# A change to a kernel

A Trainium2 kernel in raw Bass. Each change is traced through the code before it is run; then its result is given, and at the end why.

## The inputs

From the reference program:

~~~python
D_MODEL = 1024
BATCH = 1
SEQ = 512
DEPTH = 2
HEAD_DIM = 64
N_HEADS = D_MODEL // HEAD_DIM
BRANCH_WIDTH = N_HEADS * HEAD_DIM
N_MIXERS = 2
DILATED_PAIRS = ((128, 1), (512, 4), (2048, 16))
N_DIL_GROUPS = len(DILATED_PAIRS)
T5_BUCKETS = 32
T5_MAX_DISTANCE = 1024
GRID_W = 64
NA_ROWS = 8
NA_COLS = 16
NA_COL_BLOCK = 16
NA_SLAB = NA_COL_BLOCK + NA_COLS
RMS_EPS = 1e-6
NEG_INF = -1e30
N_A_LAYERS = (DEPTH + N_MIXERS - 1) // N_MIXERS
N_B_LAYERS = DEPTH // N_MIXERS
A_IN_COLS = N_DIL_GROUPS * 3 * BRANCH_WIDTH + BRANCH_WIDTH
B_IN_COLS = 4 * BRANCH_WIDTH
DEPTH_2 = 1
RWKV_HEADS = 8
RWKV_HEAD_DIM = 64
RWKV_WIDTH = RWKV_HEADS * RWKV_HEAD_DIM
DECAY_LORA = 64
ICLR_LORA = 64
GN_EPS = 64e-5
ATT_HEADS = 8
ATT_HEAD_DIM = 64
ATT_WIDTH = ATT_HEADS * ATT_HEAD_DIM
KV_LATENT = 128
IDX_HEADS = 8
IDX_HEAD_DIM = 64
TOPK_MAX = 256
Q_BLOCK = 128
NUM_BUCKETS = 32
MAX_DISTANCE = 128
NORM_EPS = 1e-6
N_SHIFT = 3 * RWKV_WIDTH + DECAY_LORA + ICLR_LORA
def setup_inputs(seed=0):
    out = dict(first_inputs(seed))
    for name, value in second_inputs(seed + 1).items():
        if name != "x":
            out[name + "_2"] = value
    return out
def setup_inputs(seed=0):
    import zlib
    import numpy as np
    out = dict(_drawn_inputs(seed))
    spreads = {}
    factors = {'norm_gain': 8.0,
     'a_q_gain': 8.0,
     'a_k_gain': 8.0,
     't5_bias': 8.0,
     'b_q_gain': 8.0,
     'b_k_gain': 8.0,
     'b_rpb': 7.016,
     'ada_b_2': 5.012,
     'norm_g_2': 4.584,
     'w2_2': 7.31,
     'a0_2': 2.811,
     'k_k_2': 49.984,
     'k_a_2': 4.95,
     'lnx_g_2': 64.0,
     'lnx_b_2': 200.0,
     'kv_norm_g_2': 24.944,
     'w_uk_2': 3.067,
     'rel_bias_2': 42.914,
     'w0_2': 3.783}
    for name, (base, spread) in spreads.items():
        noise = np.random.default_rng([zlib.crc32(name.encode()), seed]).standard_normal(out[name].shape)
        drawn = base * np.exp(spread * noise) if base else spread * noise
        out[name] = __import__('jax').numpy.asarray(drawn.astype(out[name].dtype))
    for name, factor in factors.items():
        out[name] = (out[name] * factor).astype(out[name].dtype)
    return out
~~~

## The kernel

This version passes the check below. Parts that the changes do not touch are left out, as marked.

~~~python
from contextlib import ExitStack
import numpy as np
import concourse.bass as bass
from concourse import mybir
F32 = mybir.dt.float32
F32R = mybir.dt.float32r
ALU = mybir.AluOpType
ACT = mybir.ActivationFunctionType
P = 128
SEQ = 512
D = 1024
KT = D // P
HEADS = 16
HD = 64
PAIRS = HEADS // 2
# ... lines 16 to 18 left out
RING = 3
PRE = 2
# ... lines 21 to 34 left out
CH = 64
LINE = 16
NCH = SEQ // CH
# ... lines 38 to 107 left out
    T.held = []
    nc.all_engine_barrier()
def col(tile, k):
    return tile[:, k:k + 1]
def stage_in(nc, T, I, next_src):
    with ExitStack() as ctx:
        sb = lambda n, s: ctx.enter_context(nc.sbuf_tensor(n, s, F32))
        sem = lambda n: T.sem(n)
        ps_t = ctx.enter_context(nc.psum_tensor("si_turn", [P, 4, 512], F32))
        ps_rows = ctx.enter_context(nc.psum_tensor("si_rows", [P, 2, 512], F32))
        ps_ss = ctx.enter_context(nc.psum_tensor("si_ss", [P, 512], F32))
# ... lines 119 to 129 left out
        s_sq, s_ss, s_ln, s_eps = sem("si_sq"), sem("si_ss"), sem("si_ln"), sem("si_eps")
        sq = sb("si_sq_x", [P, KT, SEQ])
# ... lines 132 to 141 left out
        with nc.Block() as block:
# ... lines 143 to 211 left out
            def _(act):
# ... lines 213 to 230 left out
                nc.scalar.activation(T.wh[:, 0, :, :], raw[:, 0, :, :], ACT.Copy).then_inc(s_wh[0], 1)
                act.wait_ge(s_ss, 1)
                act.wait_ge(s_eps, 1)
                nc.scalar.activation(T.rn[:, :], ps_ss[:, :], ACT.Ln, scale=1.0 / D, bias=T.eps[:, 0:1]).then_inc(s_ln, 1)
                act.wait_ge(s_ln, 1)
                nc.scalar.activation(T.rn[:, :], T.rn[:, :], ACT.Exp, scale=-0.5).then_inc(s_ln, 1)
                act.wait_ge(s_ng, 48)
            @block.vector
            def _(dve):
                nc.vector.memset(T.eps[:, 0:1], EPS).then_inc(s_eps, 1)
                for k in range(KT):
                    dve.wait_ge(s_turn, k + 1)
                    nc.vector.tensor_copy(T.X0[:, k, :], ps_t[:, k % 4, :]).then_inc(s_kept, 1)
                    if k % 2:
                        dve.wait_ge(s_sq, k + 1)
                        nc.vector.tensor_tensor(sq[:, k - 1, :], sq[:, k - 1, :], sq[:, k, :], ALU.add).then_inc(s_add, 1)
                dve.wait_ge(s_w[1], 16)
                nc.vector.tensor_copy(T.wh[:, 1, :, :], raw[:, 1, :, :]).then_inc(s_wh[1], 1)
                for j in (1, 0):
                    dve.wait_ge(s_wh[j], 1)
                    nc.vector.tensor_tensor(T.wl[:, j, :, :], raw[:, j, :, :], T.wh[:, j, :, :], ALU.subtract).then_inc(s_wl, 1)
def add_square(nc, dve, T, sq, squared, added, k):
# ... lines 253 to 255 left out
    nc.vector.tensor_tensor(T.rn[:, :], T.rn[:, :], sq[:, k % 2, :], ALU.add).then_inc(added, 1)
def idle_products(nc, T, out, count):
    for _ in range(count):
        nc.tensor.matmul(out, T.pair_ones_r, T.pair_ones_r, start=True, stop=True)
# ... lines 260 to 266 left out
def first_two(pe, nc, outs, high, low, T, s_hh, s_low, done):
    matmul = nc.tensor.matmul
    idle_products(nc, T, outs[0][:, 0:P], 10)
    for k in range(KT):
        pe.wait_ge(s_hh, k + 1)
        for out, wh, wl in zip(outs, high, low):
            matmul(out, wl[:, k, :], T.HH[:, k, :], start=(k == 0), stop=False)
            matmul(out, wh[:, k, :], T.HH[:, k, :], start=False, stop=False)
    for k in range(KT):
        pe.wait_ge(s_low, k + 1)
        for out, wh in zip(outs, high):
# ... lines 278 to 283 stand in the diff
    GATE = NQK
    UNITS = NQK + 1 + (2 if L.turn_v else 4)
    NR = NQK + (2 if L.turn_v else 1)
    VB = 0 if L.turn_v else G
# ... lines 288 to 291 left out
    STEPS = PAIRS * ROWS
# ... lines 293 to 296 left out
    X, Y, HH, HL = L.x, L.y, T.HH, T.HL
    N_RING = NR * PAIRS + KT
    order = [("ring", n) for n in range(PRE, RING)]
    feed = {}
    for p in range(PAIRS):
        for u in range(UNITS):
            now = []
            if u < NR and NR * p + u + RING < N_RING:
                now.append(("ring", NR * p + u + RING))
# ... lines 306 to 308 left out
            order += now
    first_free = len(order)
    first_out = PRE + len([b for b in order if b[0] == "ring"])
    order += [("ring", n) for n in range(first_out, N_RING)]
    order += [("next", j) for j in range(PRE)]
    place = {b: n for n, b in enumerate(order)}
    slot0 = T.slot0
    T.slot0 = (slot0 + N_RING) % RING
# ... lines 317 to 319 left out
    def wait_slot_free(eng, b):
        if b[0] == "v":
            if b[1]:
                eng.wait_ge(s_proj, UNITS * b[1])
        elif b[0] == "next":
            eng.wait_ge(s_op, KT - RING + b[1] + 1)
        elif b[1] >= RING:
            p, u = divmod(b[1] - RING, NR)
            if p < PAIRS:
                eng.wait_ge(s_proj, UNITS * p + u + 1)
            else:
                eng.wait_ge(s_op, b[1] - RING - NR * PAIRS + 1)
    def slot_of(b):
        if b[0] == "v":
            return RING + b[2]
        return (slot0 + b[1] + (N_RING if b[0] == "next" else 0)) % RING
# ... lines 336 to 350 left out
    with ExitStack() as ctx:
        sb = lambda n, s: ctx.enter_context(nc.sbuf_tensor(f"{name}_{n}", s, F32))
        pb = lambda n, s: ctx.enter_context(nc.psum_tensor(f"{name}_{n}", s, F32))
        rb = lambda n, s: ctx.enter_context(nc.sbuf_tensor(f"{name}_{n}", s, F32R))
        sem = lambda n: T.sem(f"{name}_{n}")
        raw = sb("w_raw", [P, RAW, KT, P])
        wh, wl = T.wh, T.wl
# ... lines 358 to 362 left out
        sq = sb("sq", [P, 2, SEQ])
        sqh, sql = rb("sq_high", [P, SEQ]), rb("sq_low", [P, SEQ])
        gtmp = sq[:, 0, :]
        rn = sb("rn", [P, SEQ])
        bias = sb("bias", [P, L.bias_heads, L.bias_cols])
# ... lines 368 to 371 left out
        ngain = T.norm_gain[:, L.index, :]
# ... lines 373 to 377 left out
        if L.masked:
# ... lines 379 to 383 left out
            ada_w = sb("ada_w", [P, ADA_SLOTS, D])
            ada_sum = sb("ada_sum", [P, 3, D])
# ... lines 386 to 393 left out
        ps_ss = pb("ss", [P, 512])
        bank_of = lambda n: L.head_banks[n] if n < UNITS else n % 2
        proj_bank = lambda n: ps_s[:, bank_of(n) - 2, :] if bank_of(n) >= 2 else ps_proj[:, bank_of(n), :]
# ... lines 397 to 401 left out
        s_hh, s_yh = sem("h_high"), sem("y_high")
        s_yl = sem("y_low")
        s_bias = [sem(f"bias{i}") for i in range(L.bias_heads)]
        s_bm = sem("bias_masked")
        s_nsq, s_nss, s_nln, s_nr, s_ht = sem("nsq"), sem("nss"), sem("nln"), sem("nr"), sem("ht")
        s_low = sem("h_low")
        s_g, s_acc = sem("gains_ready"), sem("squares_added")
        s_proj, s_pf = sem("projected"), sem("proj_free")
        s_sq, s_ss, s_ln, s_r = sem("squared"), sem("sum_sq"), sem("ln"), sem("r")
# ... lines 411 to 413 left out
        s_S, s_l1, s_l2 = sem("scores_ready"), sem("peak_a"), sem("logits_ready")
        s_exp = sem("probs_ready")
        s_Ta, s_Tb, s_pa, s_pbk = sem("turned_a"), sem("turned_b"), sem("pt_a"), sem("pt_b")
# ... lines 417 to 422 stand in the diff
        def _(sp):
            def load(n):
                sp.dma_start(raw[:, n % RAW, :, :], block_src(order[n])).then_inc(s_w[n % RAW], 16)
# ... lines 426 to 436 left out
            for n in range(RAW, len(order)):
# ... lines 438 to 440 left out
        def _(pe):
            def sum_squares(p, u):
                n = NQK * p + u
# ... lines 444 to 449 stand in the diff
                n = UNITS * p + u
                if bank_of(n) in [bank_of(m) for m in range(n)]:
                    pe.wait_ge(s_pf, bank_user(n) + 1)
                out = proj_bank(n)
                if u < NR:
                    b = ("ring", NR * p + u)
# ... lines 456 to 461 stand in the diff
                            sum_squares(p, u - 1)
                        if p == 0 and (u, k) in L.squares_at:
                            sum_squares(0, L.squares_at.index((u, k)))
# ... lines 465 to 470 left out
                else:
# ... lines 472 to 475 left out
                    for k in range(KT):
                        mm = split_product(nc, out[:, 0:VW].rearrange("p (g n) -> p g n", g=G),
                                           HH[:, k, cs], HL[:, k, cs], wvh[:, :, k, :], wvl[:, :, k, :], k == 0,
                                           k == KT - 1)
                mm.then_inc(s_proj, 1)
# ... lines 481 to 531 left out
            def out_product(m, k):
                b = ("ring", NR * PAIRS + m)
                i = slot_of(b)
                if k == 0:
# ... lines 536 to 538 left out
                    if m >= 2:
                        pe.wait_ge(s_xn, m - 1)
                if m < EARLY:
                    pe.wait_ge(s_yl, k + 1)
                mm = split_product(nc, ps_proj[:, m % 2, :], wh[:, i, k, :], wl[:, i, k, :], HH[:, k, :], HL[:, k, :],
# ... lines 544 to 549 left out
            def modulate(n):
                if n == 0:
                    pe.wait_ge(s_as, MODS)
                mm = nc.tensor.matmul(ps_mod[:, n:n + 1], ada_sum[:, n // KT, n % KT * P:(n % KT + 1) * P],
# ... lines 554 to 562 stand in the diff
                for t in range(STEPS + 1):
                    p, r = divmod(t, ROWS)
                    if t < STEPS:
                        scores(t)
# ... lines 567 to 607 left out
            pe.wait_ge(s_ln, NQK * PAIRS)
            pe.wait_ge(s_acc, KT - 2)
            nc.tensor.matmul(ps_ss[:, :], T.ones, T.rn[:, :], start=True, stop=False)
            pe.wait_ge(s_nsq, KT)
            nc.tensor.matmul(ps_ss[:, :], T.ones, sq[:, (KT - 1) % 2, :], start=False, stop=True).then_inc(s_nss, 1)
            idle_products(nc, T, ps_proj[:, 0, :][:, 0:P], 20)
        @block.scalar
        def _(act):
            def load_bias(head):
                act.dma_start((raw_bias if L.masked else bias)[:, head % L.bias_heads, :], L.bias_ap(head))\
                    .then_inc(s_bias[head % L.bias_heads], 16)
            def split_high(b):
                n = place[b]
# ... lines 621 to 631 stand in the diff
            def inv_norm(p, u):
                n = NQK * p + u
                act.wait_ge(s_ss, n + 1)
                if n:
                    act.wait_ge(s_pf, UNITS * p + u if u else UNITS * (p - 1) + NQK)
                nc.scalar.activation(rn[:, :], ps_ss[:, :], ACT.Ln, scale=1.0 / HD, bias=T.eps[:, 0:1]).then_inc(s_ln, 1)
                act.wait_ge(s_ln, n + 1)
# ... lines 639 to 644 stand in the diff
                        act.wait_ge(s_sql, n - 1)
                    if p and u == 0:
                        act.wait_ge(s_pf, UNITS * (p - 1) + GATE + 1)
                    nc.scalar.activation(sq[:, u % 2, :], proj_bank(UNITS * p + u), ACT.Square).then_inc(s_sq, 1)
# ... lines 649 to 651 left out
                    nc.scalar.activation(sqh[:, :], sq[:, u % 2, :], ACT.Copy).then_inc(s_sqh, 1)
                if u == GATE:
# ... lines 654 to 656 left out
                    nc.scalar.activation(gtmp, proj_bank(UNITS * p + u), ACT.Exp, scale=-1.0).then_inc(s_ge, 1)
                    if L.masked:
                        act.wait_ge(s_ge, p + 1)
                        nc.scalar.activation(gtmp, gtmp, ACT.Ln, bias=T.ones[:, 0:1]).then_inc(s_gl, 1)
                        act.wait_ge(s_gl, p + 1)
                        nc.scalar.activation(gtmp, gtmp, ACT.Exp, scale=-1.0).then_inc(s_gs, 1)
                for b in feed[p, u]:
                    split_high(b)
            def exps(t, h):
# ... lines 666 to 673 left out
                nc.scalar.activation(into[:, h, 0:n], logits[:, h, 0:n], ACT.Exp, scale=-1.0,
                                     bias=col(peak, 2 * h + 1), accum_out=col(total, h)).then_inc(s_exp, 1)
                if r == L.bias_at and 2 * p + h + L.bias_heads < HEADS:
                    load_bias(2 * p + h + L.bias_heads)
            def y_high(k):
                act.wait_ge(s_y, 4 * (k + 1))
                if k == 0:
                    act.wait_ge(s_proj, UNITS * PAIRS)
                nc.scalar.activation(HH[:, k, :], Y[:, k, :], ACT.Copy).then_inc(s_yh, 1)
            def act_normal(t, h):
# ... lines 684 to 688 left out
                nc.scalar.activation(probs[:, h, 0:n], raw_probs[:, h, 0:n], ACT.Copy, scale=col(inv, h)).then_inc(s_pn, 1)
# ... lines 690 to 754 left out
            for m in range(KT):
# ... lines 756 to 762 left out
                nc.scalar.activation(sq[:, m % 2, :] if m else T.rn[:, :], L.x_out[:, m, :], ACT.Square).then_inc(s_nsq, 1)
            act.wait_ge(s_nss, 1)
            nc.scalar.activation(T.rn[:, :], ps_ss[:, :], ACT.Ln, scale=1.0 / D, bias=T.eps[:, 0:1]).then_inc(s_nln, 1)
            act.wait_ge(s_nln, 1)
            nc.scalar.activation(T.rn[:, :], T.rn[:, :], ACT.Exp, scale=-0.5).then_inc(s_nr, 1)
        @block.gpsimd
        def _(pool):
            def split_low(b):
                n = place[b]
                pool.wait_ge(s_wh, n + 1)
                nc.gpsimd.tensor_tensor(low(slot_of(b)), raw[:, n % RAW, :, :], high(slot_of(b)),
                                        ALU.subtract).then_inc(s_wl, 1)
            def mask(head):
# ... lines 776 to 779 left out
                for c0, w, r0, m0 in L.mask_plan:
                    nc.gpsimd.tensor_tensor(bias[:, head % L.bias_heads, c0:c0 + w], raw_bias[:, head % L.bias_heads, r0:r0 + w],
                                            T.band[:, m0:m0 + w], ALU.add).then_inc(s_bm, 1)
            for b in order[:RING - PRE]:
                split_low(b)
            def after_unit(p, u):
                if u < NQK:
                    n = NQK * p + u
                    pool.wait_ge(s_sqh, n + 1)
                    nc.gpsimd.tensor_tensor(sql[:, :], sq[:, u % 2, :], sqh[:, :], ALU.subtract).then_inc(s_sql, 1)
# ... lines 790 to 804 left out
            for k in range(KT):
                pool.wait_ge(s_yh, k + 1)
                nc.gpsimd.tensor_tensor(HL[:, k, :], Y[:, k, :], HH[:, k, :], ALU.subtract).then_inc(s_yl, 1)
            for b in order[first_free:]:
# ... lines 809 to 820 stand in the diff
            dve.wait_ge(s_g, G)
            def take(p, u):
                n = UNITS * p + u
                src = proj_bank(n)
                d = p % 2
                if u < NQK:
                    dve.wait_ge(s_r, NQK * p + u + 1)
                    if u % 2 == 0:
                        out = qk[:, d, u, :].rearrange("p (r j) -> p r j", j=P)[:, :, ::-1]
                        v = lambda x: x.rearrange("p (r j) -> p r j", j=P)
                        nc.vector.scalar_tensor_tensor(out=out, in0=v(src), scalar=col(gains, u), in1=v(rn[:, :]),
                                                       op0=ALU.mult, op1=ALU.mult).then_inc(s_pf, 1)
                    else:
                        nc.vector.scalar_tensor_tensor(out=qk[:, d, u, :], in0=src, scalar=col(gains, u), in1=rn[:, :],
                                                       op0=ALU.mult, op1=ALU.mult).then_inc(s_pf, 1)
                elif u == GATE:
                    if L.masked:
                        dve.wait_ge(s_gs, p + 1)
                    else:
                        dve.wait_ge(s_ge, p + 1)
                        nc.vector.tensor_scalar(gtmp, gtmp, 1.0, None, ALU.add).then_inc(s_gs, 1)
# ... lines 842 to 845 left out
                elif L.turn_v:
                    dve.wait_ge(s_proj, n + 1)
                    out = vfm[:, :] if u == GATE + 1 else vt[:, d, :, :].rearrange("p c n -> p (c n)")
                    nc.vector.tensor_copy(out, src).then_inc(s_pf, 1)
                else:
                    dve.wait_ge(s_proj, n + 1)
# ... lines 852 to 983 left out
def dilated_attention(nc, T, I, L):
    NQK, GATE, V0, VT = 6, 6, 7, 12
    UNITS, NR, VB, RAW = 13, 8, 2, 3
    EARLY, ROWS = 5, 4
    STEPS = PAIRS * ROWS
    VW = 3 * P
    WIN, BIAS = 256, 6 * P
# ... lines 991 to 998 left out
    X, Y, HH, HL = T.X0, T.Y, T.HH, T.HL
# ... lines 1000 to 1013 left out
    order = [("ring", n) for n in range(PRE, RING)]
# ... lines 1015 to 1031 left out
    T.slot0 = (slot0 + ring_no(N_RING)) % RING
# ... lines 1033 to 1038 left out
        elif b[1] in IN_V:
# ... lines 1040 to 1046 left out
    def slot_of(b):
        if b[0] == "v":
            return RING + b[2]
        if b[0] == "ring" and b[1] in IN_V:
            return RING + IN_V.index(b[1])
        return (slot0 + (ring_no(N_RING) + b[1] if b[0] == "next" else ring_no(b[1]))) % RING
# ... lines 1053 to 1075 left out
    with ExitStack() as ctx:
        sb = lambda n, s: ctx.enter_context(nc.sbuf_tensor(f"a_{n}", s, F32))
        pb = lambda n, s: ctx.enter_context(nc.psum_tensor(f"a_{n}", s, F32))
        rb = lambda n, s: ctx.enter_context(nc.sbuf_tensor(f"a_{n}", s, F32R))
        sem = lambda n: T.sem(f"a_{n}")
        raw = sb("w_raw", [P, RAW, KT, P])
        wh, wl = T.wh, T.wl
# ... lines 1083 to 1087 left out
        sq = sb("sq", [P, 2, SEQ])
        sqh, sql = rb("sq_high", [P, SEQ]), rb("sq_low", [P, SEQ])
        gtmp = sq[:, 0, :]
        rn = sb("rn", [P, SEQ])
        bias = sb("bias", [P, 2, BIAS])
# ... lines 1093 to 1098 left out
        ngain = T.norm_gain[:, 0, :]
# ... lines 1100 to 1104 left out
        ps_ss = pb("ss", [P, 512])
        bank_of = lambda n: HEAD_BANKS[n] if n < UNITS else n % 2
        banks = [ps_proj[:, 0, :], ps_proj[:, 1, :], ps_s[:, 0, :], ps_s[:, 1, :], ps_pt[:, 0, :], ps_pt[:, 1, :], ps_o[:, :]]
        proj_bank = lambda n: banks[bank_of(n)]
        out_bank = lambda m: banks[m % 6]
# ... lines 1110 to 1113 left out
        s_hh, s_yh, s_yl, s_ht, s_low = sem("h_high"), sem("y_high"), sem("y_low"), sem("ht"), sem("h_low")
        s_bias, s_neg = [sem(f"bias{h}") for h in range(2)], sem("bias_edges")
        s_nsq, s_nss, s_nln, s_nr = sem("nsq"), sem("nss"), sem("nln"), sem("nr")
        s_g, s_acc = sem("gains_ready"), sem("squares_added")
        s_proj, s_pf = sem("projected"), sem("proj_free")
        s_sq, s_ss, s_ln, s_r = sem("squared"), sem("sum_sq"), sem("ln"), sem("r")
        s_sqh, s_sql = sem("sq_high"), sem("sq_low")
        s_ge, s_gl, s_gs = sem("gate_exp"), sem("gate_ln"), sem("gate_step")
        s_S, s_l2, s_exp = sem("scores_ready"), sem("logits_ready"), sem("exps_ready")
        s_swap, s_chain, s_ew = sem("stats_swapped"), sem("share_step"), sem("weights_exp")
        s_pn = sem("probs_normal")
# ... lines 1125 to 1130 stand in the diff
        def _(sp):
            def load(n):
                sp.dma_start(raw[:, n % RAW, :, :], block_src(order[n])).then_inc(s_w[n % RAW], 16)
            def load_bias(head):
# ... lines 1135 to 1139 left out
                near = bias[:, h, 0:4 * P]
# ... lines 1141 to 1143 left out
                sp.dma_start(bias[:, h, 4 * P:], rows(A_NEAR, [1, P], [REL, 2], [1, P])).then_inc(s_bias[h], 16)
# ... lines 1145 to 1151 left out
            bias_after = {place["ring", NR * p + 7 + RING]: p for p in range(PAIRS)}
            for n in range(RAW, len(order)):
# ... lines 1154 to 1162 left out
        def _(pe):
            def sum_squares(p, u):
                n = NQK * p + u
                pe.wait_ge(s_sql, n + 1)
                if n:
                    pe.wait_ge(s_ln, n)
                nc.tensor.matmul(ps_ss[:, :], T.pair_ones_r, sql[:, :], start=True, stop=False)
                nc.tensor.matmul(ps_ss[:, :], T.pair_ones_r, sqh[:, :], start=False, stop=True).then_inc(s_ss, 1)
# ... lines 1171 to 1240 left out
            def out_product(m, k):
                b = ("ring", NR * PAIRS + m)
                i = slot_of(b)
                if k == 0:
# ... lines 1245 to 1253 left out
                    if m >= 6:
                        pe.wait_ge(s_xn, m - 5)
                if m < EARLY:
                    pe.wait_ge(s_yl, k + 1)
                mm = split_product(nc, out_bank(m), high(i)[:, k, :], low(i)[:, k, :], HH[:, k, :], HL[:, k, :],
# ... lines 1259 to 1264 stand in the diff
            for u in range(2, UNITS):
                project(0, u)
            for p in range(PAIRS):
# ... lines 1268 to 1276 left out
                    elif kind in UNIT_OF:
                        for m in UNIT_OF[kind]:
                            out_product(m, i)
# ... lines 1280 to 1291 stand in the diff
                n = place[b]
                act.wait_ge(s_w[n % RAW], 16 * (n // RAW + 1))
                wait_slot_free(act, b)
                nc.scalar.activation(high(slot_of(b)), raw[:, n % RAW, :, :], ACT.Copy).then_inc(s_wh, 1)
            def inv_norm(p, u):
# ... lines 1297 to 1300 left out
                nc.scalar.activation(rn[:, :], ps_ss[:, :], ACT.Ln, scale=1.0 / HD, bias=T.eps[:, 0:1]).then_inc(s_ln, 1)
                act.wait_ge(s_ln, n + 1)
                nc.scalar.activation(rn[:, :], rn[:, :], ACT.Exp, scale=-0.5).then_inc(s_r, 1)
            def after_projection(p, u):
                act.wait_ge(s_proj, UNITS * p + u + 1)
                if u < NQK:
# ... lines 1307 to 1311 left out
                    nc.scalar.activation(sq[:, u % 2, :], proj_bank(UNITS * p + u), ACT.Square).then_inc(s_sq, 1)
# ... lines 1313 to 1315 left out
                    nc.scalar.activation(sqh[:, :], sq[:, u % 2, :], ACT.Copy).then_inc(s_sqh, 1)
                if u == GATE:
                    act.wait_ge(s_sql, NQK * p + NQK - 1)
                    nc.scalar.activation(gtmp, proj_bank(UNITS * p + u), ACT.Exp, scale=-1.0).then_inc(s_ge, 1)
                    act.wait_ge(s_ge, p + 1)
                    nc.scalar.activation(gtmp, gtmp, ACT.Ln, bias=T.ones[:, 0:1]).then_inc(s_gl, 1)
                    act.wait_ge(s_gl, p + 1)
                    nc.scalar.activation(gtmp, gtmp, ACT.Exp, scale=-1.0).then_inc(s_gs, 1)
                for b in feed[p, u]:
                    split_high(b)
            def exps(p, t):
                for h in range(2):
                    act.wait_ge(s_l2, 2 * (4 * p + t) + h + 1)
                    for part in range(2):
                        e = probs[:, t, h, part * WIN:(part + 1) * WIN]
                        nc.scalar.activation(e, e, ACT.Exp, scale=-1.0, bias=stat[:, own, part, t, h, 0:1],
                                             accum_out=stat[:, own, part, t, h, 1:2]).then_inc(s_exp, 1)
            def weights(p):
                act.wait_ge(s_chain, CHAIN * p + 3)
                nc.scalar.activation(diff[:, :, :], diff[:, :, :], ACT.Exp).then_inc(s_ew, 1)
            def keep_pt(p, t):
# ... lines 1337 to 1340 left out
                nc.scalar.activation(pt[:, 0, :, :], ps_pt[:, 0, :].rearrange("p (c n) -> p c n", n=P), ACT.Copy).then_inc(s_pa, 1)
            def y_high(k):
                act.wait_ge(s_y, k + 1)
                if k == 0:
                    act.wait_ge(s_proj, UNITS * PAIRS)
                nc.scalar.activation(HH[:, k, :], Y[:, k, :], ACT.Copy).then_inc(s_yh, 1)
            for k in range(KT):
                act.wait_ge(s_ht, k + 1)
                nc.scalar.activation(HH[:, k, :], Y[:, k, :], ACT.Copy).then_inc(s_hh, 1)
            for b in order[:RING - PRE]:
                split_high(b)
# ... lines 1352 to 1355 left out
            for p in range(PAIRS):
                for kind, i in plan(p):
# ... lines 1358 to 1364 left out
                    elif kind == "D" and p == PAIRS - 1:
                        split_high(("ring", IN_V[0]))
                    elif kind == "T":
                        keep_pt(p, i)
                        if p == PAIRS - 1 and i == 1:
                            split_high(("ring", IN_V[1]))
                    elif kind == "u":
                        if 1 <= i <= NQK:
                            inv_norm(p + 1, i - 1)
# ... lines 1374 to 1380 stand in the diff
                if m == 0:
                    act.wait_ge(s_pf, UNITS * PAIRS)
# ... lines 1383 to 1392 stand in the diff
                n = place[b]
                pool.wait_ge(s_wh, n + 1)
                nc.gpsimd.tensor_tensor(low(slot_of(b)), raw[:, n % RAW, :, :], high(slot_of(b)),
                                        ALU.subtract).then_inc(s_wl, 1)
            for h in range(2):
                for c0 in (WIN, WIN + P + HD):
                    nc.gpsimd.memset(bias[:, h, c0:c0 + HD], NEG).then_inc(s_neg, 1)
            for b in order[:RING - PRE]:
                split_low(b)
            for p in range(PAIRS):
                for u in range(UNITS):
                    if u < NQK:
                        n = NQK * p + u
                        pool.wait_ge(s_sqh, n + 1)
                        nc.gpsimd.tensor_tensor(sql[:, :], sq[:, u % 2, :], sqh[:, :], ALU.subtract).then_inc(s_sql, 1)
                    for b in feed[p, u]:
                        split_low(b)
            for k in range(KT):
                pool.wait_ge(s_yh, k + 1)
                nc.gpsimd.tensor_tensor(HL[:, k, :], Y[:, k, :], HH[:, k, :], ALU.subtract).then_inc(s_yl, 1)
# ... lines 1413 to 1418 stand in the diff
                nc.vector.scalar_tensor_tensor(out=Y[:, k, :], in0=X[:, k, :], scalar=col(ngain, k),
                                               in1=T.rn[:, :], op0=ALU.mult, op1=ALU.mult).then_inc(s_ht, 1)
            for k in range(KT):
                dve.wait_ge(s_hh, k + 1)
                nc.vector.tensor_tensor(HL[:, k, :], Y[:, k, :], HH[:, k, :], ALU.subtract).then_inc(s_low, 1)
            dve.wait_ge(s_small, 16 * 2 * NQK)
            for n in range(0, NQK, 2):
                nc.vector.tensor_scalar(col(gains, n), col(gains, n), HD ** -0.5, None, ALU.mult).then_inc(s_g, 1)
            dve.wait_ge(s_g, 3)
            def take(p, u):
                n = UNITS * p + u
                src = proj_bank(n)
                d = p % 2
                def normal(out, x, r):
                    return nc.vector.scalar_tensor_tensor(out=out, in0=x, scalar=col(gains, u), in1=r, op0=ALU.mult, op1=ALU.mult)
                if u < NQK:
                    dve.wait_ge(s_r, NQK * p + u + 1)
                    if u == 0:
                        times = lambda a, c: a[:, c * P:(c + 1) * P].rearrange("p (t j) -> p t j", t=4)
                        for c in range(4):
                            done = normal(by_tile(qk[:, d, 0, :])[:, 3 - c, :, ::-1], times(src, c), times(rn[:, :], c))
                    elif u == 1:
                        for to, j0, j1 in ROLL:
                            done = normal(in_time(qk[:, d, 1, :], to, to + j1 - j0), runs(src, j0, j1), runs(rn[:, :], j0, j1))
                    elif u % 2 == 0:
                        v = lambda x: x.rearrange("p (r j) -> p r j", j=P)
                        done = normal(v(qk[:, d, u, :])[:, :, ::-1], v(src), v(rn[:, :]))
                    else:
                        done = normal(qk[:, d, u, :], src, rn[:, :])
# ... lines 1448 to 1451 left out
                elif u == V0:
                    dve.wait_ge(s_proj, n + 1)
# ... lines 1454 to 1456 left out
                elif u == VT:
                    dve.wait_ge(s_proj, n + 1)
                    nc.vector.tensor_copy(vt[:, d, :, 0:P], src.rearrange("p (c n) -> p c n", n=P)).then_inc(s_pf, 1)
                else:
                    dve.wait_ge(s_proj, n + 1)
# ... lines 1462 to 1598 left out
    def __init__(self, nc, T, name, tile, blocks, first=PRE):
        self.slots, self.tile, self.blocks = tile.shape[1], tile, blocks
# ... lines 1601 to 1629 left out
def modulated_projections(nc, T, I):
    X, HH, HL = T.X0, T.HH, T.HL
    with ExitStack() as ctx:
        sb = lambda n, s: ctx.enter_context(nc.sbuf_tensor(f"m_{n}", s, F32))
        pb = lambda n, s: ctx.enter_context(nc.psum_tensor(f"m_{n}", s, F32))
        sem = lambda n: T.sem(f"m_{n}")
        rb = lambda n, s: ctx.enter_context(nc.sbuf_tensor(f"m_{n}", s, F32R))
        wt = sb("wt", [P, 6, KT, P])
        wh, wl = T.wh, T.wl
# ... lines 1639 to 1644 left out
        sq = sb("sq", [P, 1, SEQ])
        rn = sb("rn", [P, SEQ])
# ... lines 1647 to 1649 left out
        ps_ss = pb("ss", [P, 512])
# ... lines 1651 to 1653 left out
        s_nln, s_ht = sem("lat_ln"), sem("ht")
        s_low = sem("h_low")
        s_proj, s_take = sem("projected"), sem("taken")
        s_hh, s_wh, s_wl, s_wi = sem("h_high"), sem("w_high"), sem("w_low"), sem("wwi_split")
# ... lines 1658 to 1667 left out
        ring = Ring(nc, T, "m", wt, blocks)
        NU = len(plan)
        slot0 = T.slot0
        slot = lambda u: (slot0 + u) % RING
        T.slot0 = (slot0 + NU) % RING
# ... lines 1673 to 1720 left out
        def _(act):
            def split_high(u):
                ring.wait(act, u)
                if u >= RING:
                    act.wait_ge(s_proj, u - RING + 1)
                nc.scalar.activation(wh[:, slot(u), :, :], ring.at(u), ACT.Copy).then_inc(s_wh, 1)
# ... lines 1727 to 1793 left out
def sparse_attention(nc, T, I):
    QI, KI, Q, LAT = TILE0["qi"], TILE0["ki"], TILE0["q"], TILE0["ckv"]
    AH, HP = 8, 4
    STEPS = 4 * HP
# ... lines 1798 to 1800 left out
    with ExitStack() as ctx:
        sb = lambda n, s: ctx.enter_context(nc.sbuf_tensor(f"s_{n}", s, F32))
        pb = lambda n, s: ctx.enter_context(nc.psum_tensor(f"s_{n}", s, F32))
        sem = lambda n: T.sem(f"s_{n}")
# ... lines 1805 to 1810 left out
        wh, wl = T.wh, T.wl
        now, before = sb("now", [P, 2, SEQ]), T.Y[:, 2:4, :]
# ... lines 1813 to 1830 left out
        s_proj, s_pt_k, s_mix, s_zero = sem("projected"), sem("parts_kept"), sem("mixed"), sem("zero")
        w_in = I["w_in_2"][0].rearrange("(k p) n -> p k n", p=P)
        plan = S_PLAN
        NU = len(plan)
        slot0 = T.slot0
        slot = lambda u: (slot0 + u) % RING
        T.slot0 = (slot0 + NU) % RING
        issue = [3] * (NI - 1) + [7]
        rest, slots = NU * KT - sum(issue), 2 * STEPS + 2
# ... lines 1840 to 1990 left out
        def _(act):
            def split_high(u):
                act.wait_ge(s_wr[u % RAW], 16 * (u // RAW + 1))
                if u >= RING:
                    act.wait_ge(s_proj, u - RING + 1)
                nc.scalar.activation(wh[:, slot(u), :, :], wraw[:, u % RAW, :, :], ACT.Copy).then_inc(s_wh, 1)
# ... lines 1997 to 2031 left out
            def prepare(*names):
                t = F.t
                for name in names:
                    if name in ("e_w", "e_a"):
# ... lines 2036 to 2038 left out
                        op = nc.scalar.activation(t[0] if name == "e_w" else t[2], extra, ACT.Exp, scale=-1.0,
                                                  bias=T.rvec[:, at, 0:1])
# ... lines 2041 to 2197 left out
        def _(dve):
# ... lines 2199 to 2232 left out
            def soft_peak(t, h):
                i, j = divmod(t, HP)
                w = (i + 1) * P
                if i == 0:
                    bias = table[:, 2 * j + h, 512 - w:512]
                else:
                    dve.wait_ge(s_bm, 2 * (t - HP) + h + 1)
                    bias = bm[:, h, 0:w]
# ... lines 2241 to 2327 left out
def recurrent(nc, T, I, next_src):
# ... lines 2329 to 2333 left out
    STEPS = [("mt", "s"), ("m0", "v"), ("nt", "v"), ("pq", "v"), ("bt", "s"), ("kt", "s"), ("z1", "s"), ("vt", "s"),
# ... lines 2335 to 2346 left out
    with ExitStack() as ctx:
        sb = lambda n, s: ctx.enter_context(nc.sbuf_tensor(f"r_{n}", s, F32))
        pb = lambda n, s: ctx.enter_context(nc.psum_tensor(f"r_{n}", s, F32))
        sem = lambda n: T.sem(f"r_{n}")
# ... lines 2351 to 2354 left out
        mt, X, Z = (sb(n, [P, NCH, CH]) for n in ("mt", "x", "z"))
# ... lines 2356 to 2361 left out
        wl, vec = T.rwl, T.rvec
# ... lines 2363 to 2368 left out
        earlier, upto, eye, reset, pairs_t = (mask(*CONST_COLS[n]) for n in ("earlier", "upto", "eye", "reset", "pairs_turned"))
# ... lines 2370 to 2938 left out
def merge(nc, T, I, out):
    X, HH, HL, Y = T.X0, T.HH, T.HL, T.Y
    BANKS = 6
    SPLIT = ZU + 1
    with ExitStack() as ctx:
        sb = lambda n, s: ctx.enter_context(nc.sbuf_tensor(f"f_{n}", s, F32))
        pb = lambda n, s: ctx.enter_context(nc.psum_tensor(f"f_{n}", s, F32))
        sem = lambda n: T.sem(f"f_{n}")
# ... lines 2947 to 2957 left out
        sq, rn = sb("sq", [P, 2, SEQ]), sb("rn", [P, LINE])
# ... lines 2959 to 2965 left out
        s_proj, s_exp, s_sig, s_step, s_take = sem("projected"), sem("exp"), sem("sigmoid"), sem("step"), sem("taken")
# ... lines 2967 to 2969 left out
        s_acc = sem("squares_added")
        s_norm = [sem("normal_dve"), sem("normal_act")]
        s_sq, s_ss, s_ln, s_r, s_o, s_turn, s_tok = (
            sem(n) for n in ("sq", "ss", "ln", "r", "o", "turned", "token_major"))
# ... lines 2974 to 2994 left out
        ring = Ring(nc, T, "f", wt, blocks, SPLIT + 1)
# ... lines 2996 to 3071 left out
        def _(act):
            def split_high(b):
                if b == SPLIT:
                    act.wait_ge(T.s_next_raw, 16)
                else:
                    ring.wait(act, b)
                if b >= ZU + RING:
                    product_done(act, last_use[b - RING])
                nc.scalar.activation(high(b)[:, :, :], raw_of(b), ACT.Copy).then_inc(s_wh, 1)
# ... lines 3081 to 3218 left out
def build(nc, I, out):
# ... lines 3220 to 3222 left out
    with ExitStack() as ctx:
        sb = lambda n, s: ctx.enter_context(nc.sbuf_tensor(n, s, F32))
        T = Space()
        T.held = []
        def sem(name):
            T.held.append(nc.alloc_semaphore(name=name))
            return T.held[-1]
        T.sem = sem
        T.stored = nc.alloc_semaphore(name="stored")
        T.s_kvw, T.s_tab = nc.alloc_semaphore(name="kv_weights"), nc.alloc_semaphore(name="rel_table")
        T.s_scr = nc.alloc_semaphore(name="tables_stored")
        T.s_rvec = nc.alloc_semaphore(name="rwkv_vectors")
        T.s_next_raw = nc.alloc_semaphore(name="merge_w_raw")
        T.s_wr = [nc.alloc_semaphore(name=f"sparse_w{i}") for i in range(S_RAW)]
        T.consts = sb("consts", [P, CONST_COLS["all"][1]])
        part = lambda n: T.consts[:, CONST_COLS[n][0]:CONST_COLS[n][0] + CONST_COLS[n][1]]
        T.ident, T.ones, T.pair_ones = part("ident"), part("ones"), part("pair_ones")
        T.X0, T.Y = sb("X0", [P, KT, SEQ]), sb("Y", [P, KT, SEQ])
        T.HH, T.HL = (ctx.enter_context(nc.sbuf_tensor(n, [P, KT, SEQ], F32R)) for n in ("h_high", "h_low"))
        ctx.enter_context(nc.sbuf_tensor("edge", [P, LINE // 2 + 2 * LINE], F32, side="right"))
        rings = ctx.enter_context(ExitStack())
        ring = lambda name, slots: rings.enter_context(nc.sbuf_tensor(name, [P, slots, KT, P], F32R, side="right"))
        T.wh, T.wl = ring("w_high", RING), ring("w_low", RING)
        T.slot0 = 0
        T.pair_ones_r = ctx.enter_context(nc.sbuf_tensor("pair_ones_r", [P, P], F32R))[:, :]
        T.eps = sb("eps", [P, LINE])
        T.norm_gain = sb("norm_gain", [P, 4, KT])
        T.rn = sb("rn", [P, SEQ])
        T.mod_lines = sb("mod", [P, 2 * LINE])
        T.mod, T.wi = T.mod_lines[:, 0:MODS], sb("wi", [P, 2 * LINE])
        T.causal = part("causal")
# ... lines 3254 to 3263 left out
        with nc.sbuf_tensor("rwkv_in", [P, C_SHIFTED, SEQ], F32) as rw, \
                nc.sbuf_tensor("rwkv_w", [P, 512], F32) as T.rwl, nc.sbuf_tensor("rwkv_vec", [P, 8, 4], F32) as T.rvec, \
                nc.sbuf_tensor("index_in", [P, C_TILES - C_INDEX, SEQ], F32) as index_in, \
                nc.sbuf_tensor("sparse_w_raw", [P, S_RAW, KT, P], F32) as T.wraw, \
                nc.sbuf_tensor("rwkv_masks", [P, SEQ], F32) as rwkv_masks, nc.sbuf_tensor("rwkv_decay", [P, 4, NCH], F32) as rwkv_decay:
# ... lines 3269 to 3277 left out
            with nc.sbuf_tensor("sparse_in", [P, C_INDEX - C_SHIFTED, SEQ], F32) as sp_in, \
                    nc.sbuf_tensor("sparse_table", [P, 8, 512], F32) as T.table:
# ... lines 3280 to 3299 left out
    arrays, I = {}, {}
# ... lines 3301 to 3303 left out
        I[name] = nc.dram_tensor(f"in_{name}_dram", a.shape, _mybir.dt.from_np(a.dtype), kind="ExternalInput").ap()
# ... lines 3305 to 3308 left out
~~~

## The check

Each version is built for the chip and then run in the instruction-level simulator with its race detector on. The run must end, and the outputs must be finite and agree with the reference within bounds. A version can fail by a data race, a semaphore race, a deadlock, NaN or inf, wrong values, a read of memory that it has not written, or a refusal by the build. The simulator fills memory that was never written with NaN and refuses most reads of bytes that still belong to an earlier tile.

## Change 1, to the kernel above

~~~diff
--- before.py
+++ after.py
@@ -278,6 +278,7 @@
             mm = matmul(out, wh[:, k, :], T.HL[:, k, :], start=False, stop=(k == KT - 1))
             if k == KT - 1:
                 mm.then_inc(done, 1)
+RAW_LOW = 2
 def attention_layer(nc, T, I, L):
     G = L.groups
     NQK = 2 * G
@@ -417,6 +418,9 @@
         s_O, s_rc, s_pn = sem("o_ready"), sem("inv_ready"), sem("probs_normal")
         s_y = sem("y_kept")
         s_op, s_xn = sem("out_proj"), sem("x_new")
+        s_last_sq, s_last_row, s_sum, s_raw_low = sem("last_square"), sem("last_raw_row"), sem("sum_added"), sem("raw_rows_low")
+        s_high_used, s_low_used, s_scaled = sem("raw_high_used"), sem("raw_low_used"), sem("units_scaled")
+        s_row_ss, s_row_ln, s_row_r = sem("row_ss"), sem("row_ln"), sem("row_r")
         in_slot = [[u for u in range(UNITS) if L.at[u] == s] for s in range(SLOTS)]
         block = ctx.enter_context(nc.Block())
         @block.sync
@@ -444,6 +448,8 @@
                 pe.wait_ge(s_sql, n + 1)
                 if n:
                     pe.wait_ge(s_ln, n)
+                else:
+                    pe.wait_ge(s_row_ln, 1)
                 nc.tensor.matmul(ps_ss[:, :], T.pair_ones_r, sql[:, :], start=True, stop=False)
                 nc.tensor.matmul(ps_ss[:, :], T.pair_ones_r, sqh[:, :], start=False, stop=True).then_inc(s_ss, 1)
             def project(p, u):
@@ -456,6 +462,8 @@
                     wait_split(pe, b)
                     i = slot_of(b)
                     for k in range(KT):
+                        if p == 0 and u == 2:
+                            pe.wait_ge(s_low, k + 1)
                         mm = split_product(nc, out, wh[:, i, k, :], wl[:, i, k, :], HH[:, k, :], HL[:, k, :], k == 0,
                                            k == KT - 1)
                         if p and k == 3 and 1 <= u <= NQK:
@@ -554,9 +562,28 @@
                                       T.ones[:, 0:1], start=True, stop=True)
                 if n == MODS - 1:
                     mm.then_inc(s_mod, 1)
-            slots = [slot_of(("ring", u)) for u in range(2)]
-            first_two(pe, nc, [proj_bank(u) for u in range(2)], [wh[:, i] for i in slots], [wl[:, i] for i in slots],
-                      T, s_hh, s_low, s_proj)
+            def raw_two():
+                outs = [(proj_bank(u), slot_of(("ring", u))) for u in range(2)]
+                for k in range(KT):
+                    if k == KT - 1:
+                        pe.wait_ge(s_last_row, 2)
+                    for out, i in outs:
+                        nc.tensor.matmul(out, wl[:, i, k, :], HH[:, k, :], start=(k == 0), stop=False)
+                        mm = nc.tensor.matmul(out, wh[:, i, k, :], HH[:, k, :], start=False, stop=False)
+                    mm.then_inc(s_high_used, 1)
+                    if k == 1:
+                        pe.wait_ge(s_sum, 1)
+                        nc.tensor.matmul(ps_ss[:, :], T.ones, T.rn[:, :], start=True, stop=True).then_inc(s_row_ss, 1)
+                for k in range(KT):
+                    if k >= RAW_LOW:
+                        pe.wait_ge(s_raw_low, k - RAW_LOW + 1)
+                    for out, i in outs:
+                        mm = nc.tensor.matmul(out, wh[:, i, k, :], HL[:, k, :], start=False, stop=(k == KT - 1))
+                        if k == KT - 1:
+                            mm.then_inc(s_proj, 1)
+                    if k < KT - 1:
+                        mm.then_inc(s_low_used, 1)
+            raw_two()
             for u in range(2, UNITS):
                 project(0, u)
             def a_steps():
@@ -621,11 +648,20 @@
                 act.wait_ge(s_w[n % RAW], 16 * (n // RAW + 1))
                 wait_slot_free(act, b)
                 nc.scalar.activation(high(slot_of(b)), raw[:, n % RAW, :, :], ACT.Copy).then_inc(s_wh, 1)
+            nc.scalar.activation(sq[:, 0, :], X[:, KT - 1, :], ACT.Square).then_inc(s_last_sq, 1)
+            nc.scalar.activation(Y[:, KT - 1, :], X[:, KT - 1, :], ACT.Copy, scale=col(ngain, KT - 1)).then_inc(s_last_row, 1)
+            act.wait_ge(s_last_row, 1)
+            nc.scalar.activation(HH[:, KT - 1, :], Y[:, KT - 1, :], ACT.Copy).then_inc(s_last_row, 1)
+            act.wait_ge(s_row_ss, 1)
+            nc.scalar.activation(T.rn[:, :], ps_ss[:, :], ACT.Ln, scale=1.0 / D, bias=T.eps[:, 0:1]).then_inc(s_row_ln, 1)
+            act.wait_ge(s_row_ln, 1)
+            nc.scalar.activation(T.rn[:, :], T.rn[:, :], ACT.Exp, scale=-0.5).then_inc(s_row_r, 1)
+            for b in order[:RING - PRE]:
+                split_high(b)
             for k in range(KT):
                 act.wait_ge(s_ht, k + 1)
+                act.wait_ge(s_high_used, k + 1)
                 nc.scalar.activation(HH[:, k, :], Y[:, k, :], ACT.Copy).then_inc(s_hh, 1)
-            for b in order[:RING - PRE]:
-                split_high(b)
             act.wait_ge(T.s_scr, 96)
             for head in range(L.bias_heads):
                 load_bias(head)
@@ -639,6 +675,8 @@
                 nc.scalar.activation(rn[:, :], rn[:, :], ACT.Exp, scale=-0.5).then_inc(s_r, 1)
             def after_projection(p, u):
                 act.wait_ge(s_proj, UNITS * p + u + 1)
+                if p == 0 and u < 2:
+                    act.wait_ge(s_scaled, u + 1)
                 if u < NQK:
                     n = NQK * p + u
                     if n >= 2:
@@ -809,12 +847,29 @@
                 split_low(b)
         @block.vector
         def _(dve):
+            def scale_unit(u):
+                dve.wait_ge(s_proj, u + 1)
+                nc.vector.tensor_tensor(proj_bank(u), proj_bank(u), T.rn[:, :], ALU.mult).then_inc(s_scaled, 1)
+            dve.wait_ge(s_last_sq, 1)
+            nc.vector.tensor_tensor(T.rn[:, :], T.rn[:, :], sq[:, 0, :], ALU.add).then_inc(s_sum, 1)
+            for k in range(RAW_LOW, KT):
+                if k == KT - 1:
+                    dve.wait_ge(s_last_row, 2)
+                nc.vector.tensor_tensor(HL[:, k, :], Y[:, k, :], HH[:, k, :], ALU.subtract).then_inc(s_raw_low, 1)
+            dve.wait_ge(s_raw_low, KT - RAW_LOW)
+            dve.wait_ge(s_row_r, 1)
             for k in range(KT):
-                nc.vector.scalar_tensor_tensor(out=Y[:, k, :], in0=X[:, k, :], scalar=col(ngain, k),
-                                               in1=T.rn[:, :], op0=ALU.mult, op1=ALU.mult).then_inc(s_ht, 1)
+                nc.vector.tensor_tensor(Y[:, k, :], Y[:, k, :], T.rn[:, :], ALU.mult).then_inc(s_ht, 1)
             for k in range(KT):
+                if k == 2:
+                    scale_unit(0)
                 dve.wait_ge(s_hh, k + 1)
+                if k < KT - 1:
+                    dve.wait_ge(s_low_used, k + 1)
+                else:
+                    dve.wait_ge(s_proj, 2)
                 nc.vector.tensor_tensor(HL[:, k, :], Y[:, k, :], HH[:, k, :], ALU.subtract).then_inc(s_low, 1)
+            scale_unit(1)
             dve.wait_ge(s_small, 16 * 2 * NQK)
             for n in range(0, NQK, 2):
                 nc.vector.tensor_scalar(col(gains, n), col(gains, n), HD ** -0.5, None, ALU.mult).then_inc(s_g, 1)
@@ -1125,6 +1180,9 @@
         s_Ta, s_Tb, s_pa, s_pbk = sem("turned_a"), sem("turned_b"), sem("pt_a"), sem("pt_b")
         s_O, s_y = sem("o_ready"), sem("y_kept")
         s_op, s_xn = sem("out_proj"), sem("x_new")
+        s_free, s_gained, s_raw_high, s_raw_low = (
+            sem(n) for n in ("rows_free", "rows_gained", "raw_rows_high", "raw_rows_low"))
+        next_gain = T.norm_gain[:, 1, :]
         CHAIN = 8
         block = ctx.enter_context(nc.Block())
         @block.sync
@@ -1259,6 +1317,8 @@
                                    k == 0, k == KT - 1)
                 if k == KT - 1:
                     mm.then_inc(s_op, 1)
+                elif m == KT - 1:
+                    mm.then_inc(s_free, 1)
             slots = [slot_of(("ring", u)) for u in range(2)]
             first_two(pe, nc, [proj_bank(u) for u in range(2)], [wh[:, i] for i in slots], [wl[:, i] for i in slots],
                       T, s_hh, s_low, s_proj)
@@ -1280,12 +1340,7 @@
             for m in range(EARLY, KT):
                 for k in range(KT):
                     out_product(m, k)
-            pe.wait_ge(s_ln, NQK * PAIRS)
-            pe.wait_ge(s_acc, KT - 2)
-            nc.tensor.matmul(ps_ss[:, :], T.ones, T.rn[:, :], start=True, stop=False)
-            pe.wait_ge(s_nsq, KT)
-            nc.tensor.matmul(ps_ss[:, :], T.ones, sq[:, (KT - 1) % 2, :], start=False, stop=True).then_inc(s_nss, 1)
-            idle_products(nc, T, out_bank(3)[:, 0:P], 20)
+            idle_products(nc, T, out_bank(3)[:, 0:P], 10)
         @block.scalar
         def _(act):
             def split_high(b):
@@ -1374,7 +1429,7 @@
                         after_projection(p + 1, i)
                     elif kind == "e" and i == 7:
                         y_high(i)
-            for m in range(KT):
+            for m in range(KT - 1):
                 if m in LATE_BLOCK:
                     split_high(LATE_BLOCK[m])
                 act.wait_ge(s_xn, m + 1)
@@ -1383,10 +1438,11 @@
                 if m >= 3:
                     act.wait_ge(s_acc, m - 2)
                 nc.scalar.activation(sq[:, m % 2, :] if m else T.rn[:, :], Y[:, m, :], ACT.Square).then_inc(s_nsq, 1)
-            act.wait_ge(s_nss, 1)
-            nc.scalar.activation(T.rn[:, :], ps_ss[:, :], ACT.Ln, scale=1.0 / D, bias=T.eps[:, 0:1]).then_inc(s_nln, 1)
-            act.wait_ge(s_nln, 1)
-            nc.scalar.activation(T.rn[:, :], T.rn[:, :], ACT.Exp, scale=-0.5).then_inc(s_nr, 1)
+                nc.scalar.activation(X[:, m, :], Y[:, m, :], ACT.Copy, scale=col(next_gain, m)).then_inc(s_gained, 1)
+            for k in range(KT - 1):
+                act.wait_ge(s_gained, k + 1)
+                act.wait_ge(s_free, k + 1)
+                nc.scalar.activation(HH[:, k, :], X[:, k, :], ACT.Copy).then_inc(s_raw_high, 1)
         @block.gpsimd
         def _(pool):
             def split_low(b):
@@ -1413,6 +1469,9 @@
             pool.wait_ge(s_wl, first_free + VB)
             for b in order[first_free + VB:]:
                 split_low(b)
+            for k in range(RAW_LOW):
+                pool.wait_ge(s_raw_high, k + 1)
+                nc.gpsimd.tensor_tensor(HL[:, k, :], X[:, k, :], HH[:, k, :], ALU.subtract).then_inc(s_raw_low, 1)
         @block.vector
         def _(dve):
             for k in range(KT):
~~~

### Trace

1. The hunks, in order.
 - A constant `RAW_LOW = 2`.
 - Layer B (`attention_layer`) gets ten semaphores. `sum_squares` waits on `s_row_ln` for n = 0. `project(0, 2)` waits on `s_low` per k.
 - PE: `raw_two` replaces `first_two`. It uses the two projection banks, `ps_ss`, HH and HL.
 - ACT: square of row 7, gained row 7, HH row 7, Ln and Exp on `T.rn`; the ring split moves ahead of the HH loop; `s_scaled` waits are added.
 - DVE: sum of squares, raw HL rows 2..7, in-place scaling of Y, guarded HL rewrite, `scale_unit`.
 - Layer A (`dilated_attention`): four semaphores and `next_gain`; `s_free` on product 7; the PE tail loses four waits and two `ps_ss` matmuls and keeps 10 idle products into `out_bank(3)`.
 - ACT tail in A: `range(KT - 1)`, gained X rows, raw HH rows. Pool adds HL rows 0 and 1.

2. Layer A, HH overwrite. Could ACT overwrite HH[k] while PE still reads it? `s_free` is incremented on the last matmul of (m=7, k) for k = 0..6, giving values 1..7. ACT waits `s_free >= k + 1` for k = 0..6. The Trainium skill's TensorE page says matmuls start and complete in program order, so every earlier product's read of row k is finished too. Pool then waits `s_raw_high >= k + 1` for k = 0, 1 before writing HL. Both orders hold.

3. Layer A, X overwrite. `X[:, m, :]` is written after `act.wait_ge(s_xn, m + 1)`, so the residual read of X by the new-x step is complete. `s_gained` is waited before X is read back. `next_gain` is slice 1 of the four-slice gain tile, and `Copy` with a per-partition scale already occurs in `act_normal`.

4. Squares in A. `T.rn` takes m = 0, and sq slots 1,0,1,0,1,0 take m = 1..6. The old wait `s_acc >= KT - 2` = 6 shows that DVE adds exactly squares 1..6. At m = 3 slot 1 needs `s_acc >= 1`; at m = 6 slot 0 needs 4. Square 7 moves to layer B. The sum is complete once.

5. Layer B, sum and norm. ACT writes sq[0] from X row 7 (`s_last_sq` 1). DVE adds it into `T.rn` (`s_sum` 1). PE at k = 1 multiplies by ones into `ps_ss` (`s_row_ss` 1). ACT takes Ln, waits for `s_row_ln`, then Exp (`s_row_r` 1). DVE waits for `s_row_r`. PE's next writer of `ps_ss`, `sum_squares` at n = 0, waits for `s_row_ln`. That chain is closed.

6. Layer B, HH rows. PE reads raw HH[k] and increments `s_high_used` to k + 1, with `s_last_row >= 2` before k = 7. ACT rewrites HH[k] after `s_ht >= k + 1` and `s_high_used >= k + 1`. DVE also reads raw HH in rows 2..7, but it waits `s_raw_low >= 6` before any `s_ht`. ACT's own read of Y row 7 is covered by `s_last_row` 2. Closed.

7. Layer B, HL rows. Rows 0 and 1 come from Pool in layer A; rows 2..7 give `s_raw_low` 1..6, and PE waits k - 1, which is 1 at k = 2 and 6 at k = 7. DVE rewrites row k after `s_low_used >= k + 1` (1..7), and row 7 after `s_proj >= 2`. `project(0, 2)` then waits for `s_low` per row. The counts agree.

8. Is there a cycle? DVE stops at k = 2 in `scale_unit(0)` for `s_proj >= 1`. PE reaches it with only `s_raw_low`, `s_last_row` and `s_sum`, all given earlier. ACT's HH loop needs only `s_ht` and `s_high_used`. `after_projection(0, 1)` needs `s_scaled` 2, given after HL row 7, which needs `s_proj` 2. No loop appears, even if a square sum falls inside `project(0, 2)`.

9. `scale_unit` has one PSUM input, one SBUF input and an fp32 PSUM output, which is legal for VectorE. ACT reads the bank only after `s_scaled`, and PE reuses it only after `s_pf`.

10. The removed block in the PE tail of A held `s_ln`, `s_acc >= 6` and `s_nsq >= KT`. `ps_ss` is no longer touched there, so `s_ln` guarded nothing that remains. The idle products do remain: `idle_products(nc, T, out_bank(3)[:, 0:P], 10)`. `out_bank(3)` is `banks[3]`, or `ps_s[:, 1, :]`, which holds out product 3. Who orders DVE's reading of product 3 before these writes? Formerly `s_acc >= 6` implied square 6, hence `s_xn >= 7`, hence new x 3 was done.

11. What PE still waits on: `if m >= 6: pe.wait_ge(s_xn, m - 5)` gives `s_xn >= 1` at m = 6 and `s_xn >= 2` at m = 7. New x 3 is `s_xn` 4. Neither wait covers it, and product 3 is not rewritten by m = 6 or 7 (banks 0 and 1). An indirect route exists: PE waits for the split of block m = 7, and ACT may issue that split after a wait on `s_xn`, depending on `LATE_BLOCK`. That table is not printed. The block needs only a ring slot freed by an early product, so nothing printed forces its split after `s_xn >= 4`.

12. In time, products 5, 6 and 7 stand between the early products and the idle ones, so DVE would normally be finished. That distance is not an order. The skill's PSUM page asks for a semaphore guard by bank and quadrant between TensorE writes and VectorE reads.

13. Layer B's hand-off holds on every printed line. The one access that lost its guard is the idle write to bank 3 against DVE's read of out product 3. The forecast is an unordered PSUM access in layer A's tail, with real doubt because the unseen split table could close it.

Verdict before the run: it fails with a data race (chance of passing: 42 in 100).

### Result

The version failed with a data race.

~~~text
PsumBankConflict: PSUM bank conflict (core 0): PE WRITE(a_scores) and the earlier DVE READ(a_scores) both use PSUM bank 3, partitions 0-31, and nothing orders them: the earlier instruction is DVE instruction #930 and engine PE is only synchronized with DVE instructions through #927.
Prior Instruction I-7321 : DVE TensorTensor wait:S[a_out_proj]>=4 out=[dt.float32@Y_set+1536:[[4096, 128], [1, 32], [32, 16]]] in=[dt.float32@a_scores_set+512:[[1024, 128], [1, 512]], dt.float32@X0_set+1536:[[4096, 128], [1, 512]]] op=AluOpType.add  update:S[a_x_new]++1
Current Instruction I-4482 :  PE Matmult out=[dt.float32@a_scores_set+512:[[1024, 128], [1, 128]]] in=[dt.float32r@pair_ones_r_set:[[128, 128], [1, 128]], dt.float32r@pair_ones_r_set:[[128, 128], [1, 128]]] start_tensor_calc=True stop_tensor_calc=True tile_size=(128, 128) tile_position=(0, 0) 
~~~

## Trying a fix

Steps 10 to 12 found it: I-4482 is the idle matmul into `out_bank(3)`, PSUM bank 3, and I-7321 is DVE #930, reading product 3 after `a_out_proj` 4. PE's order ends at #927. It needs `s_xn` at 4, the count #930 brings.

~~~diff
--- before.py
+++ after.py
@@ -1341,4 +1341,5 @@
                 for k in range(KT):
                     out_product(m, k)
+            pe.wait_ge(s_xn, 4)
             idle_products(nc, T, out_bank(3)[:, 0:P], 10)
         @block.scalar
~~~

New x 3 is the fourth increment of `s_xn`, so the wait covers the DVE read of bank 3. All out products are issued before it, so new x 3 cannot depend on a later PE instruction, and no cycle appears. The remaining risk is a second fault hidden behind this one: the unprinted `LATE_BLOCK` against the shortened ACT loop, or a left-out line of layer B. The printed hand-off recounts cleanly, so a pass is likely. Chance of passing: 84 in 100.

The patched version passed the check.

The run confirms that one wait closes the reported pair and that no second fault shows in the check; the patched version was not run on a chip. The patch cures the fault with the count of the reader itself, and gives up only the freedom of the idle products to start before new x 3. The like call in `attention_layer`, into `ps_proj[:, 0, :]`, keeps `pe.wait_ge(s_nsq, KT)` and needs no mend.

## Why change 1 failed

The Trainium skill's PSUM page says that a TensorE write meeting a VectorE read in one bank and quadrant raises `PSUM_COLLISION` and can give wrong data, so a semaphore has to order them. In the passing kernel `s_nsq >= 8` implied `s_xn >= 8`. An idle write landing early would replace the first 128 columns of product 3; whether the two would overlap on a chip is uncertain and not run.

The trace in hindsight. The forecast was right, by the right cause. Steps 10 and 11 decided it: they name the removed guard, bank 3, and the `s_xn` 4 needed against the 2 that PE had. One slip: step 1 says "the PE tail loses four waits"; the diff removes three, as step 10 lists.

Step 11 left a route through `LATE_BLOCK` open because the table is not printed. The message settles that no such route orders this pair. Step 12's remark that DVE "would normally be finished" is a timing guess, and no run shows it. Layer B's hand-off, steps 5 to 9, is supported by the patched version, which passed with one added wait, in the simulator only.

To carry over. When waits are removed together with the matmuls they served, check which later write to a PSUM bank, dummy products included, relied on them, and recount the highest value of the reader's semaphore that the writer's engine still waits for, directly or through another engine's semaphore.
